# Two-layer hybrid decoder with retention, memory, dilated, windowed and latent attention

A Trainium2 kernel in raw Bass, and a series of changes to it. Each change is traced through the code, then its result is given.

The kernel gives each engine its own program, and explicit semaphores and vector drains order them. Weights stream through a ring of four slots: a DMA fills `raw`, ScalarE rounds to `whi`, VectorE forms the remainder `wlo`, and TensorE accumulates the passes into two pairs of PSUM banks, 0 to 3, which `take_copy` or `take_add` empties. Attention runs unit by unit: scores in banks 0 to 3, the row maximum and final scaling on VectorE, exponentials with row sums on ScalarE, probability transposes in bank 4 onward, and outputs in banks 6 and 7. Layout transposes in `turn_pe` and `prep_pe` rotate through banks 4 to 7. Scratch lives in `work`, and per-row statistics live in single columns of `small`.

## The inputs

The reference program's inputs, by name, type and shape:

~~~text
x: float32 [1, 256, 2048]
mem: float32 [1, 256, 2048]
norm_a: float32 [1, 2048]
w_in_a: float32 [1, 2048, 8192]
w_out_a: float32 [1, 3072, 2048]
norm_b: float32 [1, 2048]
w_in_b: float32 [1, 2048, 10240]
w_out_b: float32 [1, 3072, 2048]
w_mem_kv: float32 [2, 2048, 2048]
mem_norm_g: float32 [2048]
kv_norm_g: float32 [2048]
w_kv: float32 [2048, 12288]
final_norm_g: float32 [2048]
c_2: float32 [1, 2048]
ctx_2: float32 [1, 256, 2048]
c_ctx_2: float32 [2048]
norm_g_2: float32 [2, 2048]
ada_w_2: float32 [2, 2048, 6144]
ada_b_2: float32 [2, 6144]
swa_w_in_2: float32 [1, 2048, 5120]
swa_q_g_2: float32 [1, 128]
swa_k_g_2: float32 [1, 128]
swa_sink_2: float32 [1, 16]
swa_w_out_2: float32 [1, 2048, 2048]
mla_w_in_2: float32 [1, 2048, 2880]
mla_qa_g_2: float32 [1, 512]
mla_kva_g_2: float32 [1, 256]
mla_w_qb_2: float32 [1, 512, 3072]
mla_w_kvb_2: float32 [1, 256, 4096]
mla_qn_nope_g_2: float32 [1, 128]
mla_qn_pe_g_2: float32 [1, 64]
mla_kn_nope_g_2: float32 [1, 128]
mla_kn_pe_g_2: float32 [1, 64]
mla_w_out_2: float32 [1, 2048, 2048]
hyena_w_in_2: float32 [0, 2048, 8192]
hyena_conv_w_2: float32 [0, 3, 6144]
hyena_conv_b_2: float32 [0, 6144]
hyena_f_w1_2: float32 [0, 33, 64]
hyena_f_b1_2: float32 [0, 64]
hyena_f_w2_2: float32 [0, 64, 64]
hyena_f_b2_2: float32 [0, 64]
hyena_f_freq_2: float32 [0, 2, 64]
hyena_f_w3_2: float32 [0, 64, 8192]
hyena_skip_2: float32 [0, 2, 2048]
hyena_w_out_2: float32 [0, 2048, 2048]
diff_w_in_2: float32 [0, 2048, 8192]
diff_q_g_2: float32 [0, 128]
diff_k_g_2: float32 [0, 128]
diff_lq1_2: float32 [0, 128]
diff_lk1_2: float32 [0, 128]
diff_lq2_2: float32 [0, 128]
diff_lk2_2: float32 [0, 128]
diff_subln_g_2: float32 [0, 256]
diff_w_out_2: float32 [0, 2048, 2048]
~~~

## The kernel

This version passes the check below. Parts that the changes do not touch are left out, as marked.

~~~python
import math
from contextlib import ExitStack
import numpy as np
import concourse.bass as bass
from concourse import mybir
F32 = mybir.dt.float32
F32R = mybir.dt.float32r
I32 = mybir.dt.int32
ALU = mybir.AluOpType
ACT = mybir.ActivationFunctionType
AX = mybir.AxisListType
P = 128
D = 2048
KD = D // P
SEQ = 256
TT = SEQ // P
NB = 512
EPS = 1e-6
RING = 4
CK = 2
KSTEP = CK * P
RET_HEADS, RET_DK, RET_DV = 8, 128, 256
MEM_HEADS, MEM_DH = 4, 256
MEM_W = MEM_HEADS * MEM_DH
DIL_CONFIG = ((128, 1), (512, 4), (2048, 16))
NG = len(DIL_CONFIG)
HD = 128
MLA_HEADS, MLA_QR, MLA_KVR, MLA_ROPE = 16, 512, 256, 64
MIX_W = D + MEM_W
LOWEST = -3.0e38
NEG = -1e30
GAINS = (("mem_norm_g", 0, D), ("norm_a", 16, D), ("norm_b", 32, D), ("kv_norm_g", 48, D),
         ("norm_g_2", 64, 2 * D), ("mla_qa_g_2", 96, MLA_QR), ("mla_kva_g_2", 100, MLA_KVR))
GROWS = 102
def tables():
# ... lines 36 to 56 left out
    def axial(rot):
        half = rot // 2
        inv = 1.0 / (10000.0 ** (np.arange(0, half, 2) / half))
        row, col = tok // 64, tok % 64
        return np.stack([row[:, :, None] * inv, col[:, :, None] * inv], axis=2)
# ... lines 62 to 71 left out
    }
def at(index, add=0, div=1, mul=1):
    const, regs = index
    value = (const + add) // div * mul
    for reg, stride in regs:
        value = reg * (stride // div * mul) + value
    return value
def later(index, n, reg=None, stride=0):
    return index[0] + n, index[1] + ([(reg, stride)] if reg is not None else [])
class Product:
    def __init__(self, name, weight, rows, blocks, column, halves=1, width=NB, cond=False):
        self.name, self.weight, self.blocks, self.column = name, weight, blocks, column
        self.kt = rows // P
        self.chunks = self.kt // CK
        self.halves, self.width, self.cond = halves, width, cond
        self.start = None
        self.group = None
    def span(self):
        return self.blocks * self.chunks, self.blocks * self.halves, self.blocks * (self.halves - 1)
# ... lines 91 to 95 left out
        def body(b, j, rounds):
            base = first + b
            c = later(start, base * self.chunks)
            g = later(group, base * self.halves)
            h = later(first_half, base * (self.halves - 1))
            if j is None:
                return base, c, (g, h)
            return j * per + base, later(c, 0, j, per * self.chunks), (
                later(g, 0, j, per * self.halves), later(h, 0, j, per * (self.halves - 1)))
# ... lines 105 to 114 left out
def build(nc, a, out):
    ctx = ExitStack()
    with ctx:
        def sb(name, shape, dt=F32, where=ctx):
            return where.enter_context(nc.sbuf_tensor(name, shape, dt))
        sems = {}
        def sem(name):
            if name not in sems:
                sems[name] = ctx.enter_context(nc.semaphore(name))
            return sems[name]
# ... lines 125 to 134 left out
        magic = sb("magic", [P, 16], I32)
        work = sb("work", [P, 5120])
        ahi = sb("ahi", [P, KD, SEQ], F32R)
        alo = sb("alo", [P, KD, SEQ], F32R)
# ... lines 139 to 142 left out
        psum = ctx.enter_context(nc.psum_tensor("psum", [P, 8, NB], F32))
        flat = psum[:, :, :].rearrange("p b n -> p (b n)")
        mix_dram = nc.dram_tensor("mix_dram", (2, SEQ, MIX_W), F32, kind="Internal").ap()
        ada_dram = nc.dram_tensor("ada_dram", (2, 4, 3 * D), F32, kind="Internal").ap()
# ... lines 147 to 152 left out
        RA_V, RA_G, RA_M = 2048, 4096, 6144
# ... lines 154 to 193 left out
        def turn_of(p, c):
            starts = (p.start, p.group, p.paired)
            if c is None or isinstance(c, int):
                return tuple((start + (c or 0) * per, []) for start, per in zip(starts, p.per))
            return tuple((start, [(c, per)]) for start, per in zip(starts, p.per))
        def slot_a(kt):
            return kt
        def operand(hi, lo, at_kt, t):
            cols = slice(t * P, (t + 1) * P)
            return [(hi[:, at_kt, cols], whi), (hi[:, at_kt, cols], wlo), (lo[:, at_kt, cols], whi)]
        def of_a(kt, half, t):
            return operand(ahi, alo, kt, t)
        def of_b(kt, half, t):
            return operand(bhi, blo, kt, t)
        def of_ab(kt, half, t):
            return (of_b if half else of_a)(kt, 0, t)
        def of_mix(kt, half, t):
            return of_a(kt, 0, t) if kt < KD else of_b(kt - KD, 0, t)
        def of_latent(kt, half, t):
            return operand(ahi, alo, 4 + 2 * half + kt, t)
        def of_cond(kt, half, t):
            return [(ahi[:, kt, 0:P], whi), (ahi[:, kt, 0:P], wlo)]
        def load_weights(sp, name, c=None):
            p = prods[name]
            for b, ch, _ in p.loop(sp, turn_of(p, c), p.blocks):
                col = p.column(b, 0 if c is None else c)
                for k in range(p.chunks):
                    slot = (ch[0] + k) % RING
                    sp.wait_ge(raw_free, at(ch, k + 1))
                    src = p.weight[k * KSTEP:(k + 1) * KSTEP, bass.ds(col, p.width)]
                    sp.dma_start(raw[:, slot, :, 0:p.width], src.rearrange("(u p) n -> p u n", p=P))\
                        .then_inc(raw_in[slot], 16)
        def round_hi(act, p, ch, k):
            slot = (ch[0] + k) % RING
            act.wait_ge(raw_in[slot], at(ch, k + RING, RING, 16))
            act.wait_ge(split_free, at(ch, k + 1))
            nc.scalar.activation(whi[:, slot, :, 0:p.width], raw[:, slot, :, 0:p.width], ACT.Copy)\
                .then_inc(hi_ready, 1)
        def rest_lo(dve, p, ch, k):
            slot = (ch[0] + k) % RING
            dve.wait_ge(hi_ready, at(ch, k + 1))
            nc.vector.tensor_tensor(wlo[:, slot, :, 0:p.width], raw[:, slot, :, 0:p.width],
                                    whi[:, slot, :, 0:p.width].bitcast(F32), ALU.subtract).then_inc(lo_ready, 1)
            dve.wait_ge(lo_ready, at(ch, k + 1))
            dve.sem_inc(raw_free, 1)
        def split(eng, part, name, take=None, c=None):
            p = prods[name]
            turn = turn_of(p, c)
            if take is None:
                for b, ch, g in p.loop(eng, turn, p.blocks):
                    for k in range(p.chunks):
# ... lines 245 to 249 left out
                for k in range(min(2, p.chunks)):
                    part(eng, p, ch, k)
                take(b - 1, later(ch, -p.chunks), (later(g[0], -p.halves), later(g[1], 1 - p.halves)), p)
                for k in range(2, p.chunks):
                    part(eng, p, ch, k)
            b = p.blocks - 1
            take(b, later(turn[0], b * p.chunks),
                 (later(turn[1], b * p.halves), later(turn[2], b * (p.halves - 1))), p)
        def multiply(pe, name, operands, c=None):
            p = prods[name]
            tiles = 1 if p.cond else TT
            for b, ch, (g, _) in p.loop(pe, turn_of(p, c), p.blocks):
                for k in range(p.chunks):
                    slot = (ch[0] + k) % RING
                    pe.wait_ge(lo_ready, at(ch, k + 1))
                    for half in range(p.halves):
                        pair = (g[0] + half) % 2
                        if k == 0:
                            pe.wait_ge(bank_free[pair], at(g, half + 2, 2))
                        for t in range(tiles):
                            for u in range(CK):
                                passes = operands(k * CK + u, half, t)
                                for n, (left, right) in enumerate(passes):
                                    last = nc.tensor.matmul(
                                        psum[:, 2 * pair + t, 0:p.width], left, right[:, slot, u, 0:p.width],
                                        start=(k == 0 and u == 0 and n == 0),
                                        stop=(k == p.chunks - 1 and u == CK - 1 and n == len(passes) - 1))
                        if k == p.chunks - 1 and half < p.halves - 1:
                            last.then_inc(first_half_done, 1)
                    last.then_inc(split_free, 1)
        def await_group(eng, ch, h, half, p):
            if half < p.halves - 1:
                eng.wait_ge(first_half_done, at(h, 1))
            else:
                eng.wait_ge(split_free, at(ch, p.chunks + RING))
        def take_copy(dst, halves=1):
            def take(b, ch, gh, p):
                for half in range(halves):
                    pair = (gh[0][0] + half) % 2
                    await_group(nc.scalar, ch, gh[1], half, p)
                    to = dst(b, half)
                    parts, tiles, width = to.shape[0], to.shape[1], to.shape[2]
                    nc.scalar.activation(to, psum[0:parts, 2 * pair:2 * pair + tiles, 0:width], ACT.Copy)\
                        .then_inc(bank_free[pair], 1)
            return take
        gated_scr = work[:, 2048:2048 + TT * NB].rearrange("p (t n) -> p t n", t=TT)
        def take_add(residuals, gates=None):
            def take(b, ch, gh, p):
                for half, res in enumerate(residuals):
                    pair = (gh[0][0] + half) % 2
                    cols = bass.ds(b * NB, NB)
                    nc.vector.drain()
                    await_group(nc.vector, ch, gh[1], half, p)
                    acc = psum[:, 2 * pair:2 * pair + TT, :]
                    if gates is not None:
                        gate = gates[half][:, cols].unsqueeze(1).to_broadcast([P, TT, NB])
                        nc.vector.tensor_tensor(gated_scr, acc, gate,
                                                ALU.mult)
                        nc.vector.drain()
                        nc.vector.tensor_tensor(res[:, :, cols], res[:, :, cols],
                                                gated_scr, ALU.add)\
                            .then_inc(bank_free[pair], 1)
                    else:
                        nc.vector.tensor_tensor(res[:, :, cols], acc, res[:, :, cols], ALU.add)\
                            .then_inc(bank_free[pair], 1)
            return take
        def rsqrt(x, n):
            dve, y, h, t = nc.vector, small[:, 64:64 + n], small[:, 72:72 + n], small[:, 80:80 + n]
            x = x[:, 0:n]
            dve.tensor_scalar(x, x, EPS, None, ALU.add)
            dve.drain()
            dve.tensor_scalar(y.bitcast(I32), x.bitcast(I32), 1, None, ALU.logical_shift_right)
            dve.tensor_scalar(h, x, 0.5, None, ALU.mult)
            dve.drain()
            dve.tensor_tensor(y.bitcast(I32), magic[:, 0:n], y.bitcast(I32), ALU.subtract)
            dve.drain()
            for _ in range(4):
                dve.tensor_tensor(t, y, y, ALU.mult)
                dve.drain()
                dve.tensor_tensor(t, t, h, ALU.mult)
                dve.drain()
                dve.tensor_scalar(t, t, -1.0, 1.5, ALU.mult, ALU.add)
                dve.drain()
                dve.tensor_tensor(y, y, t, ALU.mult)
                dve.drain()
            dve.tensor_copy(x, y)
            dve.drain()
        def row_scale(src, scr, tiles, width):
            dve = nc.vector
            for t in range(tiles):
                dve.tensor_tensor_reduce(scr(t), src(t), src(t), 1.0 / width, 0.0, ALU.mult, ALU.add,
                                         small[:, t:t + 1])
            dve.drain()
            rsqrt(small[:, 0:tiles], tiles)
        def head_norm(x, n, d, gain, scr):
            dve = nc.vector
            sq = scr[:, 0:n * d].rearrange("p (n d) -> p n d", n=n)
            dve.tensor_tensor(sq, x, x, ALU.mult)
            dve.drain()
            ss = small[:, 8:8 + n]
            dve.tensor_reduce(ss, sq, AX.X, ALU.add)
            dve.drain()
            dve.tensor_scalar(ss, ss, 1.0 / d, None, ALU.mult)
            dve.drain()
            rsqrt(ss, n)
            dve.tensor_tensor(x, x, ss.unsqueeze(2).to_broadcast([P, n, d]), ALU.mult)
# ... lines 356 to 358 left out
        def rotate(lo, hi, cos, sin, shape, scr):
            dve = nc.vector
            size = int(np.prod(shape[1:]))
            names = "abc"[:len(shape) - 1]
            dims = dict(zip(names, shape[1:]))
            pat = f"p ({' '.join(names)}) -> p {' '.join(names)}"
# ... lines 365 to 368 left out
            dve.tensor_tensor(lo, t[0], t[1], ALU.subtract)
            dve.tensor_tensor(hi, t[2], t[3], ALU.add)
            dve.drain()
        def gate_exp(act, ph, pieces, scr, index=(0, [])):
            for n, g in enumerate(pieces):
                if n:
                    act.wait_ge(sem(f"{ph}_sig_used"), at(index, n))
                size = g.shape[1]
                nc.scalar.activation(scr[:, 0:size], g, ACT.Exp, scale=-1.0).then_inc(sem(f"{ph}_sig_exp"), 1)
        def gate_mul(dve, ph, pieces, scr, index=(0, [])):
            for n, g in enumerate(pieces):
                dve.wait_ge(sem(f"{ph}_sig_exp"), at(index, n + 1))
                e = scr[:, 0:g.shape[1]]
                dve.tensor_scalar(e, e, 1.0, None, ALU.add)
                dve.drain()
                dve.reciprocal(e, e)
                dve.drain()
                dve.tensor_tensor(g, g, e, ALU.mult).then_inc(sem(f"{ph}_sig_used"), 1)
            dve.drain()
# ... lines 388 to 394 left out
        def rows_of(ph):
            return order[ph] + 1
        def split_of(ph, kt):
            return before[ph] + kt // 2
        def prep_pe(pe, ph, src, kt, tiles=TT):
            for g in range(kt // 2):
                if g == 0:
                    pe.wait_ge(rows_ready, rows_of(ph))
                if g >= 4:
                    pe.wait_ge(tiles_split, before[ph] + g - 3)
                for kk in range(2):
                    for t in range(tiles):
                        k = 2 * g + kk
                        last = nc.tensor.transpose(psum[:, 4 + g % 4, kk * SEQ + t * P:kk * SEQ + (t + 1) * P],
                                                   src(t)[:, k * P:(k + 1) * P], ident[:, :])
                last.then_inc(tiles_turned, 1)
        def prep_act(act, ph, kt, hi, gain, shift=None):
            for g in range(kt // 2):
                act.wait_ge(tiles_turned, before[ph] + g + 1)
                for kk in range(2):
                    k = 2 * g + kk
                    tile = psum[:, 4 + g % 4, kk * SEQ:(kk + 1) * SEQ]
                    scale = 1.0 if gain is None else gain(k)
                    bias = 0.0 if shift is None else shift(k)
                    last = nc.scalar.activation(hi(k), tile, ACT.Identity, scale=scale, bias=bias)
                last.then_inc(tiles_hi, 1)
        def prep_dve(dve, ph, kt, hi, lo, gain, shift=None):
            for g in range(kt // 2):
                dve.wait_ge(tiles_hi, before[ph] + g + 1)
                for kk in range(2):
                    k = 2 * g + kk
                    tile = psum[:, 4 + g % 4, kk * SEQ:(kk + 1) * SEQ]
                    if shift is not None:
                        scr = work[:, kk * SEQ:(kk + 1) * SEQ]
                        dve.tensor_scalar(scr, tile, gain(k), shift(k), ALU.mult, ALU.add)
                        dve.drain()
                        last = dve.tensor_tensor(lo(k), scr, hi(k).bitcast(F32), ALU.subtract)
                    elif gain is not None:
                        last = dve.scalar_tensor_tensor(out=lo(k), in0=tile, scalar=gain(k),
                                                        in1=hi(k).bitcast(F32), op0=ALU.mult, op1=ALU.subtract)
                    else:
                        last = dve.tensor_tensor(lo(k), tile, hi(k).bitcast(F32), ALU.subtract)
                last.then_inc(tiles_split, 1)
        def prepared(pe, ph, kt):
            pe.wait_ge(tiles_split, split_of(ph, kt))
        def norm_rows(dve, ph, src, dst, tiles=TT, width=D):
            row_scale(src, dst, tiles, width)
            for t in range(tiles):
                last = dve.tensor_scalar(dst(t), src(t), small[:, t:t + 1], None, ALU.mult)
            dve.drain().then_inc(rows_ready, 1)
        def turn_pe(pe, ph, groups, index=(0, [])):
            for n, (sources, dst) in enumerate(groups):
                bank = 4 + n % 4
                if n >= 4:
                    pe.wait_ge(sem(f"{ph}_tcopied"), at(index, n - 3))
                col = 0
                for src in sources:
                    d = src.shape[1]
                    last = nc.tensor.transpose(psum[0:d, bank, col:col + P], src, ident[:, :])
                    col += P
                last.then_inc(sem(f"{ph}_tturned"), 1)
        def turn_act(act, ph, groups, index=(0, [])):
            for n, (sources, dst) in enumerate(groups):
                act.wait_ge(sem(f"{ph}_tturned"), at(index, n + 1))
                d = sources[0].shape[1]
                nc.scalar.activation(dst, psum[0:d, 4 + n % 4, 0:len(sources) * P], ACT.Copy)\
                    .then_inc(sem(f"{ph}_tcopied"), 1)
        def att_pe(pe, ph, units, probs, probsT, index=(0, [])):
            def scores(n):
                for left, right, col, start, stop in units[n]["qk"]:
                    width = right.shape[1]
                    base = 2 * NB * (n % 2) + col
                    last = nc.tensor.matmul(flat[:, base:base + width], left, right, start=start, stop=stop)
                last.then_inc(sem(f"{ph}_scores"), 1)
            scores(0)
            scores(1)
            for n, unit in enumerate(units):
                keys = len(unit["v"])
                pe.wait_ge(sem(f"{ph}_probs"), at(index, n + 1))
                for j in range(keys):
                    last = nc.tensor.transpose(flat[:, 4 * NB + j * P:4 * NB + (j + 1) * P],
                                               probs[n % 2][:, j * P:(j + 1) * P], ident[:, :])
                last.then_inc(sem(f"{ph}_probsT"), 1)
                if n + 2 < len(units):
                    scores(n + 2)
                pe.wait_ge(sem(f"{ph}_pcopied"), at(index, n + 1))
                if n >= 2:
                    pe.wait_ge(sem(f"{ph}_taken"), at(index, n - 1))
                for j, v in enumerate(unit["v"]):
                    last = nc.tensor.matmul(psum[:, 6 + n % 2, 0:v.shape[1]], probsT[:, j * P:(j + 1) * P], v,
                                            start=(j == 0), stop=(j == keys - 1))
                last.then_inc(sem(f"{ph}_output"), 1)
            pe.wait_ge(sem(f"{ph}_taken"), at(index, len(units)))
        def att_act(act, ph, units, probs, probsT, masked, index=(0, [])):
            def exps(n):
                unit = units[n]
                width = len(unit["v"]) * P
                act.wait_ge(sem(f"{ph}_bias"), at(index, n + 1))
                bias = small[:, 34 + n % 2:35 + n % 2]
                src = flat[:, 2 * NB * (n % 2):2 * NB * (n % 2) + width] if unit["mask"] is None \
                    else masked[n % 2][:, 0:width]
                last = nc.scalar.activation(probs[n % 2][:, 0:width], src, ACT.Exp, bias=bias, scale=unit["scale"],
                                            accum_out=small[:, 36 + n % 4:37 + n % 4])
                if unit["sink"] is not None:
                    last = nc.scalar.activation(small[:, 56 + n % 4:57 + n % 4], unit["sink"], ACT.Exp, bias=bias)
                last.then_inc(sem(f"{ph}_probs"), 1)
            exps(0)
            for n, unit in enumerate(units):
                if n + 1 < len(units):
                    exps(n + 1)
                width = len(unit["v"]) * P
                act.wait_ge(sem(f"{ph}_probsT"), at(index, n + 1))
                nc.scalar.activation(probsT[:, 0:width], flat[:, 4 * NB:4 * NB + width], ACT.Copy)\
                    .then_inc(sem(f"{ph}_pcopied"), 1)
        def att_dve(dve, ph, units, masked, index=(0, [])):
            def bias(n):
                unit = units[n]
                width = len(unit["v"]) * P
                top = small[:, 32 + n % 2:33 + n % 2]
                dve.wait_ge(sem(f"{ph}_scores"), at(index, n + 1))
                src = flat[:, 2 * NB * (n % 2):2 * NB * (n % 2) + width]
                if unit["mask"] is not None:
                    dve.memset(small[:, 95:96], 0.0)
                if unit["mask"] is None:
                    dve.tensor_reduce(top, src, AX.X, ALU.max)
                else:
                    dve.tensor_tensor_reduce(masked[n % 2][:, 0:width], src, unit["mask"], 1.0, LOWEST, ALU.add,
                                             ALU.max, top)
                dve.drain()
                neg = small[:, 34 + n % 2:35 + n % 2]
                if unit["sink"] is None:
                    last = dve.tensor_scalar(neg, top, -unit["scale"], None, ALU.mult)
                else:
                    last = dve.tensor_scalar(neg, top, -unit["scale"], unit["nsink"], ALU.mult, ALU.min)
                last.then_inc(sem(f"{ph}_bias"), 1)
            def finish(n):
                unit = units[n]
                total = small[:, 36 + n % 4:37 + n % 4]
                inv = small[:, 40 + n % 2:41 + n % 2]
                dve.wait_ge(sem(f"{ph}_output"), at(index, n + 1))
                if unit["sink"] is not None:
                    dve.tensor_tensor(inv, total, small[:, 56 + n % 4:57 + n % 4], ALU.add)
                    dve.drain()
                    dve.reciprocal(inv, inv)
                else:
                    dve.reciprocal(inv, total)
                dve.drain()
                dv = unit["v"][0].shape[1]
                dve.scalar_tensor_tensor(out=unit["out"], in0=psum[:, 6 + n % 2, 0:dv], scalar=inv, in1=unit["gate"],
                                         op0=ALU.mult, op1=ALU.mult).then_inc(sem(f"{ph}_taken"), 1)
            bias(0)
            bias(1)
            for n in range(len(units)):
                if n + 2 < len(units):
                    bias(n + 2)
                finish(n)
            dve.drain()
        def unit(qk, v, scale, gate, to, mask=None, sink=None, nsink=None):
            return {"qk": qk, "v": v, "scale": scale, "gate": gate, "out": to, "mask": mask, "sink": sink,
                    "nsink": nsink}
        def wk(lo, n):
            return work[:, lo:lo + n]
        two = lambda lo, n: [wk(lo, n), wk(lo + n, n)]
        side3 = side[:, :].rearrange("p (t n) -> p t n", t=TT)
        p_rows = [proj[:, t * D:(t + 1) * D] for t in range(4)]
        mem_qg = proj[:, 0:2 * D].rearrange("p (t n) -> p t n", t=TT)
        mem_qT = proj[:, 4096:6144].rearrange("p (h d n) -> p h d n", h=MEM_HEADS, d=2)
        mem_kT = proj[:, 6144:8192].rearrange("p (h d n) -> p h d n", h=MEM_HEADS, d=2)
        mem_out = mem_qg[:, :, 0:MEM_W]
        mem_turns = []
        for h in range(MEM_HEADS):
            for x, xT in ((mem_qg, mem_qT), (side3, mem_kT)):
                mem_turns.append(([x[:, t, h * MEM_DH + d * P:h * MEM_DH + (d + 1) * P] for d in range(2)
                                   for t in range(TT)], xT[:, h].rearrange("p d n -> p (d n)")))
        mem_units = [unit([(mem_qT[:, h, d, t * P:(t + 1) * P], mem_kT[:, h, d, :], 0, d == 0, d == 1)
                           for d in range(2)],
                          [side3[:, j, MEM_W + h * MEM_DH:MEM_W + (h + 1) * MEM_DH] for j in range(TT)],
                          MEM_DH ** -0.5, mem_qg[:, t, MEM_W + h * MEM_DH:MEM_W + (h + 1) * MEM_DH],
                          mem_out[:, t, h * MEM_DH:(h + 1) * MEM_DH])
                     for h in range(MEM_HEADS) for t in range(TT)]
        mem_gates = [mem_qg[:, t, MEM_W:2 * MEM_W] for t in range(TT)]
        RW = 6 * NB
        RH = 4
        ret_x = proj[:, 0:TT * RW].rearrange("p (t n) -> p t n", t=TT)
        ret_qT = proj[:, 6144:7168].rearrange("p (h n) -> p h n", h=RH)
        ret_kT = proj[:, 7168:8192].rearrange("p (h n) -> p h n", h=RH)
        ret_out = proj[:, 8192:10240].rearrange("p (t n) -> p t n", t=TT)
# ... lines 582 to 594 left out
        def dil_turns(pair):
            groups = []
            for g in range(NG):
                for x, base in ((0, (6 + g) * NB), (1, 2 * g * NB)):
                    groups.append(([dil_x[:, t, base + h * P:base + (h + 1) * P] for h in (2 * pair, 2 * pair + 1)
                                    for t in range(TT)], dil_T[:, g, x].rearrange("p h n -> p (h n)")))
            return groups
        def dil_units(pair):
            units = []
            for hh in range(2):
                h = 2 * pair + hh
                for t in range(TT):
                    n = (t + 1) * P
                    units.append(unit(
                        [(dil_T[:, g, 0, hh, t * P:(t + 1) * P], dil_T[:, g, 1, hh, 0:n], g * n, True, True)
                         for g in range(NG)],
                        [dil_x[:, j, (2 * g + 1) * NB + h * P:(2 * g + 1) * NB + (h + 1) * P]
                         for g in range(NG) for j in range(t + 1)],
                        HD ** -0.5, dil_x[:, t, dil_gate + h * P:dil_gate + (h + 1) * P],
                        dil_out[:, t, h * P:(h + 1) * P], mask=dil_mask[t]))
            return units
        ST = 2 * TT
        swa_kv = proj[:, 0:4096].rearrange("p (t n) -> p t n", t=ST)
# ... lines 618 to 628 left out
        def swa_units(c):
            units = []
            for h in range(4):
                for t in range(ST):
                    keys = slice(0, 2 * SEQ) if t < TT else slice(SEQ, 2 * SEQ)
                    tiles = range(ST) if t < TT else range(TT, ST)
                    units.append(unit(
                        [(swa_qT[:, h, t * P:(t + 1) * P], swa_kT[:, bass.ds(c, 1), keys].rearrange("p a n -> p (a n)"), 0, True, True)],
                        [swa_kv[:, j, bass.ds(c * P + NB, P)] for j in tiles],
                        HD ** -0.5, swa_qg[:, t, NB + h * P:NB + (h + 1) * P], swa_qg[:, t, h * P:(h + 1) * P],
                        mask=swa_mask[t] if t < TT else None,
                        sink=swa_sinks[:, h:h + 1], nsink=swa_sinks[:, 4 + h:5 + h]))
            return units
        mla_gate = proj[:, 0:4096].rearrange("p (t n) -> p t n", t=TT)
        mla_q = proj[:, 4096:10240].rearrange("p (t h n) -> p t h n", t=TT, h=MLA_HEADS)
# ... lines 644 to 646 left out
        mla_probs, mla_probsT = two(0, NB), wk(1024, NB)
        mla_kpT = work[0:MLA_ROPE, 1536:2048]
        mla_qnT = wk(2048, 512).rearrange("p (h n) -> p h n", h=2)
        mla_qpT = work[0:MLA_ROPE, 2560:3072].rearrange("p (h n) -> p h n", h=2)
        mla_knT = wk(3072, 1024).rearrange("p (h n) -> p h n", h=2)
        mla_gqn, mla_gqp, mla_gkn, mla_gkp = wk(4096, 128), wk(4224, 64), wk(4288, 128), wk(4416, 64)
# ... lines 653 to 655 left out
        def mla_turns(c, pair):
            groups = []
            h0 = 2 * pair
            groups.append(([mla_q[:, t, 8 * c + h0 + x, 0:HD] for x in range(2) for t in range(TT)],
                           mla_qnT.rearrange("p h n -> p (h n)")))
            groups.append(([mla_q[:, t, 8 * c + h0 + x, HD:HD + MLA_ROPE] for x in range(2) for t in range(TT)],
                           mla_qpT.rearrange("p h n -> p (h n)")))
            for x in range(2):
                groups.append(([lat4[:, t, h0 + x, 0:HD] for t in range(ST)], mla_knT[:, x]))
            return groups
        def mla_units(c, pair):
            units = []
            for x in range(2):
                h = 2 * pair + x
                for t in range(TT):
                    q = slice(t * P, (t + 1) * P)
                    units.append(unit(
                        [(mla_qnT[:, x, q], mla_knT[:, x], 0, True, False),
                         (mla_qpT[:, x, q], mla_kpT, 0, False, True)],
                        [lat4[:, j, h, HD:2 * HD] for j in range(ST)],
                        (HD + MLA_ROPE) ** -0.5, mla_gate[:, t, (8 * c + h) * P:(8 * c + h + 1) * P],
                        mla_q[:, t, 8 * c + h, 0:HD]))
            return units
        def gain_cols(row):
            return lambda k: gcols[:, row + k:row + k + 1]
        def ada_scale(v):
            return lambda k: acols[:, v, KD + k:KD + k + 1]
        def ada_shift(v):
            return lambda k: acols[:, v, k:k + 1]
        def tile_of(t3):
            return lambda k: t3[:, k, :]
        def mix_of(lower, upper):
            return lambda k: lower[:, k, :] if k < KD else upper[:, k - KD, :]
# ... lines 689 to 724 left out
        def _(pool):
# ... lines 726 to 736 left out
            def store(ph, count, src, row, col, width):
                pool.wait_ge(sem(f"{ph}_taken"), count)
                dst = mix_dram[row, :, bass.ds(col, width)]
                pool.dma_start(token_rows(dst), src).then_inc(sem(f"{ph}_stored"), 16)
            def mix_in(ph, stores, tiles):
                for name, count in stores:
                    pool.wait_ge(sem(f"{name}_stored"), 16 * count)
                for row, dst, width in tiles:
                    pool.dma_start(dst, token_rows(mix_dram[row, :, 0:width])).then_inc(sem(f"{ph}_in"), 16)
# ... lines 746 to 765 left out
            def ada_in(layer):
                pool.wait_ge(sem("ada_stored"), 32)
                src = ada_dram[layer].rearrange("v (k p) -> v k p", p=P)
                for v in range(4):
                    pool.dma_start(arow[32 * v:32 * v + 32, :], src[v, 0:32, :]).then_inc(sem("arow_in"), 16)
                pool.dma_start(brow, a["ada_b_2"][layer, 0:2 * D].rearrange("(k p) -> k p", p=P))\
                    .then_inc(sem("arow_in"), 16)
            def gates_in(layer, ph):
                pool.wait_ge(tiles_split, split_of(ph, KD))
                for n in range(4):
                    pool.dma_start(proj[:, n * D:(n + 1) * D],
                                   ada_dram[layer, n, 2 * D:3 * D].unsqueeze(0).partition_broadcast(P))\
                        .then_inc(sem("gates_in"), 16)
                pool.dma_start(proj[:, 4 * D:5 * D],
                               a["ada_b_2"][layer, 2 * D:3 * D].unsqueeze(0).partition_broadcast(P))\
                    .then_inc(sem("gates_in"), 16)
# ... lines 782 to 813 left out
        def _(act):
            def blocks_in(dst, halves=1):
                return take_copy(dst, halves)
            def settled(ph):
                act.drain().then_inc(sem(f"{ph}_blocks"), 1)
# ... lines 819 to 823 left out
            for layer in range(2):
# ... lines 825 to 834 left out
                if layer == 0:
                    act.wait_ge(sem("mem0_stored"), 16)
                    with act.Fori(0, 2) as c:
# ... lines 838 to 844 left out
                        for n in range(8):
                            act.wait_ge(sem("ret_output"), at((n, [(c, 8)]), 1))
                            nc.scalar.activation(ret_scr[:, 0:RET_DV], psum[:, 6 + n % 2, 0:RET_DV], ACT.Square,
                                                 accum_out=small[:, 48 + n:49 + n])
# ... lines 849 to 866 left out
            act.wait_ge(sem("cond_in"), 32)
            nc.scalar.activation(csig, crow, ACT.Exp, scale=-1.0).then_inc(sem("cond_exp"), 1)
            act.wait_ge(sem("cond_turned"), 1)
            cols = psum[:, 4, 0:32].rearrange("p (v k) -> p k v", v=2)
# ... lines 871 to 877 left out
            def modulated(ph, x, y, layer):
                prep_act(act, x, KD, tile_of(ahi), ada_scale(0), ada_shift(0))
                prep_act(act, y, KD, tile_of(bhi), ada_scale(1), ada_shift(1))
# ... lines 881 to 921 left out
        def _(dve):
            dve.memset(magic[:, :], 0x5F3759DF)
            dve.sem_inc(raw_free, RING)
            for layer in range(2):
# ... lines 926 to 937 left out
                if layer == 0:
                    dve.wait_ge(sem("ret_tables"), 32)
                    dve.sem_inc(sem("ret_free"), 1)
                    with dve.Fori(0, 2) as c:
# ... lines 942 to 951 left out
                        def decayed(h):
                            dve.wait_ge(sem("ret_scores"), at((h, [(c, RH)]), 1))
                            s = ret_s[h % 2]
                            dec = ret_decay[:, bass.ds(c * RH + h, 1)].rearrange("p a n -> p (a n)")
                            dve.tensor_tensor(s[:, 0:SEQ], psum[:, h % 2, 0:SEQ], dec, ALU.mult)
                            dve.tensor_tensor(s[:, SEQ:SEQ + P], psum[:, h % 2, SEQ:SEQ + P], dec[:, 0:P], ALU.mult)\
                                .then_inc(sem("ret_decayed"), 1)
                        def gated(n):
                            h, t = n // TT, n % TT
                            dve.wait_ge(sem("ret_square"), at((n, [(c, 8)]), 1))
                            ss = small[:, 48 + n:49 + n]
                            dve.tensor_scalar(ss, ss, 1.0 / RET_DV, None, ALU.mult)
# ... lines 964 to 1036 left out
            def modulated(x, y):
                norm_rows(dve, x, x_row, n_row)
                prep_dve(dve, x, KD, tile_of(ahi), tile_of(alo), ada_scale(0), ada_shift(0))
                norm_rows(dve, y, s_row, n_row2)
                prep_dve(dve, y, KD, tile_of(bhi), tile_of(blo), ada_scale(1), ada_shift(1))
            def add_gates(layer, n):
                dve.wait_ge(sem("gates_in"), 80 * (layer + 1))
                for v in range(n):
                    dve.tensor_tensor(gates[v], gates[v], proj[:, (2 + v) * D:(3 + v) * D], ALU.add)
                dve.drain()
                for v in range(n):
                    dve.tensor_tensor(gates[v], gates[v], proj[:, 4 * D:5 * D], ALU.add)
                dve.drain()
# ... lines 1050 to 1056 left out
            def rope(x, heads, t, half, cos, sin, scr):
                q = half // 2
                x = x.rearrange("p h (s m n) -> p h s m n", s=2, m=2)
                cs, sn = (w[:, t].unsqueeze(1).to_broadcast([P, heads, 2, q]) for w in (cos, sin))
                rotate(x[:, :, :, 0], x[:, :, :, 1], cs, sn, [P, heads, 2, q], scr)
            def swa_heads(x3, gain):
                for t in range(ST):
                    x = x3[:, t, 0:NB].rearrange("p (h n) -> p h n", h=4)
                    head_norm(x, 4, HD, gain, swa_scr)
                    if t < TT:
                        rope(x, 4, t, HD // 2, swa_cos, swa_sin, swa_scr)
# ... lines 1068 to 1137 left out
        def _(pe):
            pe.sem_inc(split_free, RING)
            for free in bank_free:
                pe.sem_inc(free, 1)
            pe.wait_ge(sem("consts_in"), 16 * (1 + len(GAINS)))
            nc.tensor.transpose(psum[:, 4, 0:GROWS], grow, ident[0:GROWS, 0:GROWS]).then_inc(sem("turned0"), 1)
            probs, probsT = two(0, 768), wk(1536, 768)
            pe.wait_ge(sem("gains_turned"), 1)
            for layer in range(2):
# ... lines 1147 to 1158 left out
                if layer == 0:
                    with pe.Fori(0, 2) as c:
# ... lines 1161 to 1165 left out
                        def products(h):
                            nc.tensor.matmul(psum[:, h % 2, 0:SEQ], ret_kT[:, h, 0:P], ret_qT[:, h, :],
                                             start=True, stop=True)
                            nc.tensor.matmul(psum[:, h % 2, SEQ:SEQ + P], ret_kT[:, h, P:SEQ], ret_qT[:, h, P:SEQ],
                                             start=True, stop=True).then_inc(sem("ret_scores"), 1)
                        products(0)
                        for h in range(RH):
                            if h + 1 < RH:
                                products(h + 1)
                            pe.wait_ge(sem("ret_decayed"), at((h, [(c, RH)]), 1))
                            s = ret_s[h % 2]
                            v = [ret_x[:, j, 2 * NB + h * RET_DV:2 * NB + (h + 1) * RET_DV] for j in range(TT)]
                            for t in range(TT):
                                n = h * TT + t
                                if n >= 2:
                                    pe.wait_ge(sem("ret_taken"), at((n, [(c, 8)]), -1))
                                o = psum[:, 6 + n % 2, 0:RET_DV]
                                last = nc.tensor.matmul(o, s[:, t * P:(t + 1) * P], v[0], start=True, stop=t == 0)
                                if t:
                                    last = nc.tensor.matmul(o, s[:, SEQ:SEQ + P], v[1], start=False, stop=True)
                                last.then_inc(sem("ret_output"), 1)
                else:
                    prep_pe(pe, "kvn", n_row, KD)
                    prepared(pe, "kvn", KD)
                    with pe.Fori(0, 4) as c:
# ... lines 1191 to 1193 left out
                        for pair in range(2):
                            turn_pe(pe, "dil", dil_turns(pair), (6 * pair, [(c, 12)]))
                            pe.wait_ge(sem("dil_blocks"), at((pair, [(c, 3)]), 2))
                            pe.wait_ge(sem("dil_sig_used"), c * 2 + 2)
                            att_pe(pe, "dil", dil_units(pair), dil_probs, dil_probsT, (4 * pair, [(c, 8)]))
# ... lines 1199 to 1207 left out
            def modulated(layer, x, y):
                pe.wait_ge(sem("arow_in"), 80 * (layer + 1))
                nc.tensor.transpose(psum[:, 4, 0:P], arow, ident[:, :])
                nc.tensor.transpose(psum[:, 5, 0:32], brow, ident[0:32, 0:32]).then_inc(sem("ada_turned"), 1)
                pe.wait_ge(sem("ada_ready"), layer + 1)
                prep_pe(pe, x, n_row, KD)
                prepared(pe, x, KD)
                prep_pe(pe, y, n_row2, KD)
                prepared(pe, y, KD)
# ... lines 1217 to 1254 left out
_INS = ["x", "mem", "norm_a", "w_in_a", "w_out_a", "norm_b", "w_in_b", "w_out_b", "w_mem_kv", "mem_norm_g",
# ... lines 1256 to 1259 left out
def kernel(**inputs):
    import concourse.bacc as bacc
    from concourse.bass_utils import run_bass_kernel_spmd as run
    nc = bacc.Bacc("TRN2", target_bir_lowering=False, num_devices=1)
    arrays = {name: np.ascontiguousarray(inputs[name]) for name in _INS}
    arrays.update(tables())
    args = {name: nc.dram_tensor(f"in_{name}", x.shape, mybir.dt.from_np(x.dtype), kind="ExternalInput").ap()
            for name, x in arrays.items()}
    out = nc.dram_tensor("out", (1, SEQ, D), F32, kind="ExternalOutput").ap()
    build(nc, args, out)
    r = run(nc, [{f"in_{name}": x for name, x in arrays.items()}], core_ids=[0])
    return r.results[0]["out"]
~~~

## The check

Each version is built for the chip and then run in the instruction-level simulator with its race detector on. The run must end, and the outputs must be finite and agree with the reference within bounds. A version can fail by a data race (a PSUM bank conflict among them), a semaphore race, a deadlock, NaN or inf, wrong values, a read of memory that it has not written, or a refusal by the build. The simulator fills memory that was never written with NaN and refuses most reads of bytes that still belong to an earlier tile.

## Change 1, to the kernel above

~~~diff
--- before.py
+++ after.py
@@ -292,22 +292,20 @@
                     nc.scalar.activation(to, psum[0:parts, 2 * pair:2 * pair + tiles, 0:width], ACT.Copy)\
                         .then_inc(bank_free[pair], 1)
             return take
-        gated_scr = work[:, 2048:2048 + TT * NB].rearrange("p (t n) -> p t n", t=TT)
         def take_add(residuals, gates=None):
             def take(b, ch, gh, p):
                 for half, res in enumerate(residuals):
                     pair = (gh[0][0] + half) % 2
                     cols = bass.ds(b * NB, NB)
-                    nc.vector.drain()
                     await_group(nc.vector, ch, gh[1], half, p)
                     acc = psum[:, 2 * pair:2 * pair + TT, :]
                     if gates is not None:
                         gate = gates[half][:, cols].unsqueeze(1).to_broadcast([P, TT, NB])
-                        nc.vector.tensor_tensor(gated_scr, acc, gate,
+                        nc.vector.tensor_tensor(work[:, 0:TT * NB].rearrange("p (t n) -> p t n", t=TT), acc, gate,
                                                 ALU.mult)
                         nc.vector.drain()
                         nc.vector.tensor_tensor(res[:, :, cols], res[:, :, cols],
-                                                gated_scr, ALU.add)\
+                                                work[:, 0:TT * NB].rearrange("p (t n) -> p t n", t=TT), ALU.add)\
                             .then_inc(bank_free[pair], 1)
                     else:
                         nc.vector.tensor_tensor(res[:, :, cols], acc, res[:, :, cols], ALU.add)\
@@ -484,7 +482,6 @@
                     last = nc.tensor.matmul(psum[:, 6 + n % 2, 0:v.shape[1]], probsT[:, j * P:(j + 1) * P], v,
                                             start=(j == 0), stop=(j == keys - 1))
                 last.then_inc(sem(f"{ph}_output"), 1)
-            pe.wait_ge(sem(f"{ph}_taken"), at(index, len(units)))
         def att_act(act, ph, units, probs, probsT, masked, index=(0, [])):
             def exps(n):
                 unit = units[n]
@@ -494,9 +491,9 @@
                 src = flat[:, 2 * NB * (n % 2):2 * NB * (n % 2) + width] if unit["mask"] is None \
                     else masked[n % 2][:, 0:width]
                 last = nc.scalar.activation(probs[n % 2][:, 0:width], src, ACT.Exp, bias=bias, scale=unit["scale"],
-                                            accum_out=small[:, 36 + n % 4:37 + n % 4])
+                                            accum_out=small[:, 36 + n % 2:37 + n % 2])
                 if unit["sink"] is not None:
-                    last = nc.scalar.activation(small[:, 56 + n % 4:57 + n % 4], unit["sink"], ACT.Exp, bias=bias)
+                    last = nc.scalar.activation(small[:, 38 + n % 2:39 + n % 2], unit["sink"], ACT.Exp, bias=bias)
                 last.then_inc(sem(f"{ph}_probs"), 1)
             exps(0)
             for n, unit in enumerate(units):
@@ -513,8 +510,6 @@
                 top = small[:, 32 + n % 2:33 + n % 2]
                 dve.wait_ge(sem(f"{ph}_scores"), at(index, n + 1))
                 src = flat[:, 2 * NB * (n % 2):2 * NB * (n % 2) + width]
-                if unit["mask"] is not None:
-                    dve.memset(small[:, 95:96], 0.0)
                 if unit["mask"] is None:
                     dve.tensor_reduce(top, src, AX.X, ALU.max)
                 else:
@@ -529,11 +524,11 @@
                 last.then_inc(sem(f"{ph}_bias"), 1)
             def finish(n):
                 unit = units[n]
-                total = small[:, 36 + n % 4:37 + n % 4]
+                total = small[:, 36 + n % 2:37 + n % 2]
                 inv = small[:, 40 + n % 2:41 + n % 2]
                 dve.wait_ge(sem(f"{ph}_output"), at(index, n + 1))
                 if unit["sink"] is not None:
-                    dve.tensor_tensor(inv, total, small[:, 56 + n % 4:57 + n % 4], ALU.add)
+                    dve.tensor_tensor(inv, total, small[:, 38 + n % 2:39 + n % 2], ALU.add)
                     dve.drain()
                     dve.reciprocal(inv, inv)
                 else:
~~~

The change puts the gated product in `work[:, 0:TT * NB]`, drops the opening drain of `take_add`, the last `_taken` wait of `att_pe` and a memset, and gives row sums and sink terms two slots each. Two things are to be checked: whether `finish(n)` reads its slots before `exps(n + 2)` writes them, and whether banks 6 and 7 are read before the tensor engine's next writes.

The row sum of unit n now goes to `small[:, 36 + n % 2:37 + n % 2]`, so units 0 and 2 share column 36. `exps(2)` waits for `_bias` 3, raised by `bias(2)`, and `att_dve` issues `bias(n + 2)` ahead of `finish(n)`. `finish(0)` waits for `_output` 1, which needs `_pcopied` 1; `exps(2)` comes after that same copy on ACT and after no step of `finish`. Nothing orders the two against each other. In `mem_units`, which have no sink, `dve.reciprocal(inv, total)` reads column 36 unordered with the write by `exps(2)`, so unit 0 can be divided by the sum of unit 2.

At unit n, for n of 2 or more, `att_pe` waits for `_taken` n - 1, which leaves the last two units of a call uncovered, and group 2 of a later `turn_pe` writes bank 6 without a wait. Without the drain, the second residual's multiply also overwrites `work[:, 0:TT * NB]` unordered with the first residual's add. The slot fault is met first: it arises at unit 2, while the banks fail after a call's last unit and `add_gates` stands behind the layer loop.

Verdict: it fails with a data race.

Result: the version failed with a data race.

~~~text
RaceCondition: Single-core race (core 0)
READ(small) without proper synchronization with prior op WRITE(small) which is Activation instruction #119, but this READ is only synchronized with Activation instructions through #118.
Prior Instruction I-3171 : ACT Activation wait:S[mem0_bias]>=3 out=[dt.float32@work_set:[[5120, 128], [1, 256]], dt.float32@small_set+36:[[96, 128], [1, 1]]] in=[dt.float32@psum_set:[[4096, 128], [1, 256]], dt.float32@small_set+34:[[96, 128], [1, 1]], 0.0625, 0] func=ActivationFunctionType.Exp  update:S[mem0_probs]++1
Current Instruction I-6701 : DVE Reciprocal wait:S[mem0_output]>=1 out=[dt.float32@small_set+40:[[96, 128], [1, 1]]] in=[dt.float32@small_set+36:[[96, 128], [1, 1]]] 
~~~

## Change 2, to the kernel above

This one passes the check and is taken as given; some later changes start from it.

~~~diff
--- before.py
+++ after.py
@@ -513,8 +513,6 @@
                 top = small[:, 32 + n % 2:33 + n % 2]
                 dve.wait_ge(sem(f"{ph}_scores"), at(index, n + 1))
                 src = flat[:, 2 * NB * (n % 2):2 * NB * (n % 2) + width]
-                if unit["mask"] is not None:
-                    dve.memset(small[:, 95:96], 0.0)
                 if unit["mask"] is None:
                     dve.tensor_reduce(top, src, AX.X, ALU.max)
                 else:
~~~

## Change 3, on top of change 2

~~~diff
--- before.py
+++ after.py
@@ -292,22 +292,20 @@
                     nc.scalar.activation(to, psum[0:parts, 2 * pair:2 * pair + tiles, 0:width], ACT.Copy)\
                         .then_inc(bank_free[pair], 1)
             return take
-        gated_scr = work[:, 2048:2048 + TT * NB].rearrange("p (t n) -> p t n", t=TT)
         def take_add(residuals, gates=None):
             def take(b, ch, gh, p):
                 for half, res in enumerate(residuals):
                     pair = (gh[0][0] + half) % 2
                     cols = bass.ds(b * NB, NB)
-                    nc.vector.drain()
                     await_group(nc.vector, ch, gh[1], half, p)
                     acc = psum[:, 2 * pair:2 * pair + TT, :]
                     if gates is not None:
                         gate = gates[half][:, cols].unsqueeze(1).to_broadcast([P, TT, NB])
-                        nc.vector.tensor_tensor(gated_scr, acc, gate,
+                        nc.vector.tensor_tensor(work[:, 0:TT * NB].rearrange("p (t n) -> p t n", t=TT), acc, gate,
                                                 ALU.mult)
                         nc.vector.drain()
                         nc.vector.tensor_tensor(res[:, :, cols], res[:, :, cols],
-                                                gated_scr, ALU.add)\
+                                                work[:, 0:TT * NB].rearrange("p (t n) -> p t n", t=TT), ALU.add)\
                             .then_inc(bank_free[pair], 1)
                     else:
                         nc.vector.tensor_tensor(res[:, :, cols], acc, res[:, :, cols], ALU.add)\
@@ -484,7 +482,6 @@
                     last = nc.tensor.matmul(psum[:, 6 + n % 2, 0:v.shape[1]], probsT[:, j * P:(j + 1) * P], v,
                                             start=(j == 0), stop=(j == keys - 1))
                 last.then_inc(sem(f"{ph}_output"), 1)
-            pe.wait_ge(sem(f"{ph}_taken"), at(index, len(units)))
         def att_act(act, ph, units, probs, probsT, masked, index=(0, [])):
             def exps(n):
                 unit = units[n]
~~~

The change moves the gated product to `work[:, 0:TT * NB]` for both instructions, removes the opening drain of `take_add`, and removes the closing `_taken` wait of `att_pe`. Two things are to be checked: whether each multiply into `work[:, 0:TT * NB]` is ordered after earlier accesses there, and whether `finish` has read banks 6 and 7 before the tensor engine's next writes to them.

With two residuals, the half 0 add reads `work[:, 0:TT * NB]` and the half 1 multiply writes it. Between them stands only `await_group`, a count of matmuls, so nothing orders that overwrite after the read. This is a fault, but gated products need `add_gates`, which stands after the `for layer in range(2)` loop. The dilated attention runs inside that loop, so the second place is met first.

`dil_units(pair)` returns 4 units. Unit n puts its output in bank `6 + n % 2`. At n = 3, `att_pe` waits for `_taken` at `at(index, n - 1)`, which is 2 of this call and covers `finish(0)` and `finish(1)`. Unit 3 then ends the call with no further wait. The loop goes on to `turn_pe` for pair 1, where `bank = 4 + n % 4` and only groups with `n >= 4` wait. Group 2 transposes into bank 6 while `finish(2)`, which reads `psum[:, 6 + n % 2, 0:dv]`, is unordered with it; group 3 and `finish(3)` meet likewise in bank 7. TensorE writes a bank that VectorE can still be reading.

Verdict: it fails with a data race.

Result: the version failed with a data race.

~~~text
PsumBankConflict: PSUM bank conflict (core 0): PE WRITE(psum) and the earlier DVE READ(psum) both use PSUM bank 6, partitions 0-31, and nothing orders them: the earlier instruction is DVE instruction #1116 and engine PE is only synchronized with DVE instructions through #1114. Two engines may not access one 2048-byte PSUM bank within the same 32-partition quadrant at the same time, reads included and whether or not their bytes overlap (here partitions 0-127 on DVE and 0-127 on PE): the bank is one single-ported RAM per partition and the hardware does not arbitrate. On trn2 the NEFF runs to completion and NRT reports TRAINIUM_NC_ERROR_TYPE_PSUM_COLLISION (NRT_EXEC_COMPLETED_WITH_ERR, code 1004), a colliding read can return corrupted data and a colliding Activation or DVE write is mostly dropped; measured for every pairing of a PE write, an Activation read or write and a DVE read or write in one block, clean across quadrants and across banks. Order the two with a semaphore wait, or put them on different banks. (neuron-cc's scheduler fences such pairs, in a pass concourse does not run; Tile serializes the accesses to each PSUM bank.)
[cut]
~~~

## Change 4, on top of change 2

~~~diff
--- before.py
+++ after.py
@@ -298,7 +298,6 @@
                 for half, res in enumerate(residuals):
                     pair = (gh[0][0] + half) % 2
                     cols = bass.ds(b * NB, NB)
-                    nc.vector.drain()
                     await_group(nc.vector, ch, gh[1], half, p)
                     acc = psum[:, 2 * pair:2 * pair + TT, :]
                     if gates is not None:
~~~

The change removes the drain that `take_add` issued for each residual before `await_group`. Two things are to be checked: whether the previous add has finished reading `gated_scr` when the next multiply writes it, including between two residuals of one block, and whether earlier vector writes of `res` and `gates` have completed before `take_add` reads them.

In a block with two residuals, half 0 multiplies into `gated_scr`, drains, and issues an add that reads `gated_scr` and raises `bank_free[pair]`. Half 1 then meets `eng.wait_ge(split_free, at(ch, p.chunks + RING))`. Matmuls raise `split_free`, and those of this block waited for `lo_ready` counts raised before this take and, at `k == 0`, for `bank_free` counts of earlier blocks. The wait can pass with the half 0 add unfinished, and the half 1 multiply writes the same 1024 columns. `gated_scr` is a single slot, so nothing orders this write after that read.

`add_gates` ends in `dve.drain()`, so `gates` is complete, and each half adds into its own `res` at columns that belong to one block. The overwrite of `gated_scr` between halves decides. The Trainium skill, "PSUM — Partial Sum Buffer", calls the VectorE queue strict FIFO, and both fp32 instructions walk the block in one order, so on a chip the overwrite is likely to trail the read, though the skill does not state that order. The check's ordering rule is still broken.

Verdict: it fails with a data race.

Result: the version failed with a data race.

~~~text
RaceCondition: Single-core race (core 0)
WRITE(work) without proper synchronization with prior op READ(work) which is DVE instruction #3057, but this WRITE is only synchronized with DVE instructions through #3056.
Prior Instruction I-10333 : DVE TensorTensor out=[dt.float32@xres_set:R[DVE_tmp_10334][[4096, 128], [2048, 2], [1, 512]]] in=[dt.float32@xres_set:R[DVE_tmp_10334][[4096, 128], [2048, 2], [1, 512]], dt.float32@work_set+2048:[[5120, 128], [1, 1024]]] op=AluOpType.add  update:S[bank_free0]++1
Current Instruction I-10339 : DVE TensorTensor out=[dt.float32@work_set+2048:[[5120, 128], [1, 1024]]] in=[dt.float32@psum_set+1024:[[4096, 128], [1, 1024]], dt.float32@proj_set:R[DVE_tmp_10344][[10240, 128], [0, 2], [1, 512]]] op=AluOpType.mult 
~~~

## Change 5, to the kernel above

~~~diff
--- before.py
+++ after.py
@@ -484,7 +484,6 @@
                     last = nc.tensor.matmul(psum[:, 6 + n % 2, 0:v.shape[1]], probsT[:, j * P:(j + 1) * P], v,
                                             start=(j == 0), stop=(j == keys - 1))
                 last.then_inc(sem(f"{ph}_output"), 1)
-            pe.wait_ge(sem(f"{ph}_taken"), at(index, len(units)))
         def att_act(act, ph, units, probs, probsT, masked, index=(0, [])):
             def exps(n):
                 unit = units[n]
~~~

The change removes the wait at the end of `att_pe` for `_taken` to count all units of the call. Two things are to be checked: whether `finish` has read banks 6 and 7 for the last two units before a later `turn_pe` or `prep_pe` writes them, and whether units 0 and 1 of a following `att_pe` call find those banks released.

`dil_units(pair)` gives 4 units per call, with outputs in bank `6 + n % 2`. Inside `att_pe` the remaining `_taken` wait is `at(index, n - 1)` for `n >= 2`: 1 at unit 2 and 2 at unit 3. These cover `finish(0)` and `finish(1)`. `att_dve` runs `finish(2)` and `finish(3)` after those, and no later wait in the call counts them. The dilated loop then calls `turn_pe` for pair 1, whose groups 0 to 3 use banks 4 to 7 without waiting. Group 2 transposes into bank 6, where `finish(2)` reads `psum[:, 6 + n % 2, 0:dv]`; group 3 meets `finish(3)` in bank 7.

Units 0 and 1 of the next call wait for `_probs`. That stands behind `_bias`, raised after the closing `dve.drain()` of the previous `att_dve`, so those outputs find the banks read. The transposes do not. The Trainium skill, "PSUM — Partial Sum Buffer", says that a TensorE write and a VectorE read in one bank and quadrant at the same time are not arbitrated and raise a collision error.

Verdict: it fails with a data race.

Result: the version failed with a data race.

~~~text
PsumBankConflict: PSUM bank conflict (core 0): PE WRITE(psum) and the earlier DVE READ(psum) both use PSUM bank 6, partitions 0-31, and nothing orders them: the earlier instruction is DVE instruction #1120 and engine PE is only synchronized with DVE instructions through #1118. Two engines may not access one 2048-byte PSUM bank within the same 32-partition quadrant at the same time, reads included and whether or not their bytes overlap (here partitions 0-127 on DVE and 0-127 on PE): the bank is one single-ported RAM per partition and the hardware does not arbitrate. On trn2 the NEFF runs to completion and NRT reports TRAINIUM_NC_ERROR_TYPE_PSUM_COLLISION (NRT_EXEC_COMPLETED_WITH_ERR, code 1004), a colliding read can return corrupted data and a colliding Activation or DVE write is mostly dropped; measured for every pairing of a PE write, an Activation read or write and a DVE read or write in one block, clean across quadrants and across banks. Order the two with a semaphore wait, or put them on different banks. (neuron-cc's scheduler fences such pairs, in a pass concourse does not run; Tile serializes the accesses to each PSUM bank.)
[cut]
~~~
